# A change to a kernel

A Trainium2 kernel in raw Bass. Each change is traced through the code before it is run; then its result is given, and at the end why.

## The inputs

From the reference program:

~~~python
D_MODEL = 1024
BATCH = 1
SEQ = 512
DEPTH = 2
N_HEADS = 16
HEAD_DIM = 64
ATTN_WIDTH = N_HEADS * HEAD_DIM
DILATED_PATTERNS = ((128, 1), (512, 4), (2048, 16))
N_GROUPS = len(DILATED_PATTERNS)
FOX_Q_BLOCK = 128
ROT_DIM = HEAD_DIM // 4
ROPE_THETA = 500000.0
D_FF = -(-8 * D_MODEL // (3 * 256)) * 256
RMS_EPS = 1e-6
NEG_INF = -1e30
N_MIXERS = 2
N_A_LAYERS = (DEPTH + 1) // 2
N_B_LAYERS = DEPTH // 2
N_LRU = (DEPTH + 1) // 2
N_RET = DEPTH // 2
D_RNN = 3 * D_MODEL // 2
N_GATE_BLOCKS = 16
BLOCK_W = D_RNN // N_GATE_BLOCKS
CONV_W = 4
C_RG = 8.0
RET_HEADS = D_MODEL // 256
QK_HEAD = 256
V_HEAD = 2 * QK_HEAD
QK_DIM = RET_HEADS * QK_HEAD
V_DIM = RET_HEADS * V_HEAD
CHUNK = 128
ROPE_BASE = 10000.0
GN_EPS = 1e-5
_drawn_inputs = setup_inputs
def setup_inputs(seed=0):
    out = dict(first_inputs(seed))
    for name, value in second_inputs(seed + 1).items():
        if name != "x":
            out[name + "_2"] = value
    return out
def setup_inputs(seed=0):
    import zlib
    import numpy as np
    out = dict(_drawn_inputs(seed))
    spreads = {}
    factors = {'a_norm': 3.685, 'b_norm': 3.298, 'lru_b_a_2': 8.0, 'lru_b_x_2': 7.492}
    for name, (base, spread) in spreads.items():
        noise = np.random.default_rng([zlib.crc32(name.encode()), seed]).standard_normal(out[name].shape)
        drawn = base * np.exp(spread * noise) if base else spread * noise
        out[name] = __import__('jax').numpy.asarray(drawn.astype(out[name].dtype))
    for name, factor in factors.items():
        out[name] = (out[name] * factor).astype(out[name].dtype)
    return out
~~~

## The kernel

This version passes the check below. Parts that the changes do not touch are left out, as marked.

~~~python
from contextlib import ExitStack
import numpy as np
import concourse.bass as bass
from concourse import mybir
F32 = mybir.dt.float32
F32R = mybir.dt.float32r
ALU = mybir.AluOpType
ACT = mybir.ActivationFunctionType
AX = mybir.AxisListType
P = 128
T = 512
TB = T // P
D = 1024
DT = D // P
# ... lines 15 to 17 left out
LT = 12
# ... lines 19 to 23 left out
UNIT = 8 * P
# ... lines 25 to 32 left out
VEC = {}
# ... lines 34 to 37 left out
    VEC[_name] = _n
    _n += _count
NVEC = _n
IDENT, ONES, BAND, CLASS, NCST = 0, 128, 256, 512, 640
# ... lines 42 to 44 left out
def program(nc, ws, x, vec, cst, sel, turn_a, turn_r, decay, post1, out):
    with ExitStack() as ctx:
        def sem(name):
            return ctx.enter_context(nc.semaphore(name))
        top = [nc.sbuf_base + (-nc.sbuf_base) % 512]
        def sb(name, shape, dt=F32, at=None):
            size = int(np.prod(shape[1:])) * 4
            where = top[0] if at is None else at
            t = nc.alloc_sbuf_tensor_at(name, shape, dt, offset=where)
            if at is None:
                top[0] += size + (-size) % 32
            return t
        R = sb("R", [P, DT, T])
        operand_at = top[0]
        XH = sb("XH", [P, DT, T], F32R)
        XL = sb("XL", [P, DT, T], F32R)
# ... lines 61 to 64 left out
        VC = sb("VC", [P, NVEC])
        GV = sb("GV", [P, 2, DT])
        CST = sb("CST", [P, NCST])
        RB = sb("RB", [P, T + 16])
# ... lines 69 to 74 left out
        arena = top[0]
# ... lines 76 to 87 left out
        A_Q = a("A_Q", [P, 2, 4, T])
        keys_at = a.at
        A_K = a("A_K", [P, 2, 4, T])
# ... lines 91 to 135 left out
        B_W = a("B_W", [P, TB, NH])
        B_A = a("B_A", [P, TB, NH])
        B_L = a("B_L", [P, TB, NH])
# ... lines 139 to 162 stand in the diff
        R_QK = a("R_QK", [P, 4, T])
        R_V = a("R_V", [P, TB, T])
        R_G = a("R_G", [P, TB, T])
# ... lines 166 to 169 left out
        R_SG = sb("R_SG", [P, 2, T], at=squares_at)
        R_ST = a("R_ST", [P, 64])
        base_qk = arena + (-arena) % 512 + 2 * 16 * T * 4
        OUT = sb("OUT", [P, TB, D], at=base_qk)
        GAIN = sb("GAIN", [P, D], at=base_qk + 16384)
        R_T = [sb("R_T1", [P, 2, T], at=base_qk + 16384), sb("R_T2", [P, 2, T], at=base_qk + 16384 + 4096)]
        PS = ctx.enter_context(nc.psum_tensor("PS", [P, 8, 512], F32))
        ident = CST[:, IDENT:IDENT + P]
        ones = CST[:, ONES:ONES + P]
# ... lines 179 to 181 left out
        unit_used = sem("unit_used")
# ... lines 183 to 187 left out
        r_done = sem("r_done")
        x_hi, x_lo = sem("x_hi"), sem("x_lo")
        sq_mul, sq_sum = sem("sq_mul"), sem("sq_sum")
        stat_done, rb_var, rb_std, rb_ready = sem("stat_done"), sem("rb_var"), sem("rb_std"), sem("rb_ready")
# ... lines 192 to 206 left out
        xr_ready, xc_ready, conv_step, ch_ready, cl_ready = (
            sem("xr_ready"), sem("xc_ready"), sem("conv_step"), sem("ch_ready"), sem("cl_ready"))
        lg_ready, lsg_ready, lgs_ready = sem("lg_ready"), sem("lsg_ready"), sem("lgs_ready")
        ls_step, ls_exp, ls_ready = sem("ls_step"), sem("ls_exp"), sem("ls_ready")
        sig_done, ae_done, q_done, sqrt_done, xs_done, ix_done, bt_done, h_done, y_done = (
            sem("sig_done"), sem("ae_done"), sem("q_done"), sem("sqrt_done"), sem("xs_done"), sem("ix_done"),
            sem("bt_done"), sem("h_done"), sem("y_done"))
        lo_copied, post_mul = sem("lo_copied"), sem("post_mul")
# ... lines 215 to 319 left out
            return i == len(ITEMS_A[A_BODIES[m][1]]) - 1 or item(m, i + 1)[0] != item(m, i)[0]
        PROJECTED = [("q", 0, 0), ("q", 0, 1), ("f", 0, 0), ("k", 0, 0), ("k", 0, 1)] + [("v", 0, j) for j in range(4)]
        for c in (1, 2, 3):
# ... lines 323 to 328 stand in the diff
            ticks = []
            for i in range(lo, hi):
                ticks.append([entry for entry, there in (
# ... lines 332 to 335 left out
                if 2 <= i < B_ITEMS + 2:
                    ticks.append([("turned", i - 2, 1)])
# ... lines 338 to 346 left out
        def stat(m, kind, h, blocks):
            half, g = A_BODIES[m]
            row = 4 * (3 * half + g)
            if isinstance(blocks, slice):
                return A_ST[:, row + blocks.start:row + blocks.stop, 8 * kind + h]
            return A_ST[:, row + blocks, 8 * kind + h:8 * kind + h + 1]
        def rstd_col(g, b):
            return RB[:, T + 4 * g + b:T + 4 * g + b + 1]
        U = START
        PT0 = [0, 512, 896, 1152]
        rr_bn, gn_r = sem("rr_bn"), sem("gn_r")
        e_done, st_hi, sel_ready = sem("e_done"), sem("st_hi"), sem("sel_ready")
        gv_ready, post_sq, fold_step = sem("gv_ready"), sem("post_sq"), sem("fold_step")
        even_done, o_half, nl_step, pn_ready, rd_ready, gate_out = (
# ... lines 361 to 367 stand in the diff
            return 4 * (h % 2)
        body_banks = own_banks
        def rows_of(w, cols):
            return [ws[w + i].rearrange("p (k c) -> p k c", k=2)[:, :, cols:cols + 256] for i in range(2)]
        def source(u):
# ... lines 373 to 384 left out
            if U["BF"] <= u < U["BO"]:
                name, c, j = PROJECTED[u - U["BF"]]
                if name == "f":
                    return [ws[U["BF"]]]
                if name == "v":
                    return [ws[U["B"] + 12 * c + 8 + j]]
                return rows_of(U["B"] + 12 * (c // 2) + (4 if name == "k" else 0) + 2 * j, 256 * (c % 2))
            if U["BO"] <= u < U["F1"]:
                i = u - U["BO"]
                if i >= 6:
                    return [ws[U["BO"] + 4 * (i - 6) + 3]]
                d, i = divmod(i, 3)
# ... lines 397 to 403 stand in the diff
        block = ctx.enter_context(nc.Block())
        @block.sync
        def _(sp):
            sp.dma_start(CST[:, :], cst).then_inc(consts_in, 16)
            for i in range(2):
                columns = slice(T * i, T * i + T)
                sp.dma_start(XTOK[:, :, columns], x.rearrange("(b p) d -> p b d", p=P)[:, :, columns])\
                    .then_inc(x_half[i], 16)
            for u in range(UNITS):
                if u >= RING:
                    sp.wait_ge(unit_used, u - RING + 1)
# ... lines 415 to 425 left out
        def _(pe):
            def unit(u, kpair, hi, lo, bank, first, last, stationary, ready=None, free=None):
                s = u % RING
                pe.wait_ge(lo_ready, u + 1)
                for kk in range(2):
                    k = 2 * kpair + kk
                    if ready is not None:
                        ready(k)
                    for o in range(4):
                        if free is not None and first and kk == 0:
                            free(o)
                        if stationary:
                            cols = slice(kk * T + o * P, kk * T + (o + 1) * P)
                            pairs = [(WH[:, s, cols], hi[:, k, :]), (WH[:, s, cols], lo[:, k, :]),
                                     (WL[:, s, cols], hi[:, k, :])]
                        else:
                            cols = slice(kk * T, (kk + 1) * T)
                            xh, xl = stationary_x(hi, k, o), stationary_x(lo, k, o)
                            pairs = [(xh, WH[:, s, cols]), (xh, WL[:, s, cols]), (xl, WH[:, s, cols])]
                        for i, (l, r) in enumerate(pairs):
                            mm = pe.matmul(PS[:, bank + o, :], l, r, start=first and kk == 0 and i == 0,
                                           stop=last and kk == 1 and i == 2)
                mm.then_inc(unit_used, 1)
            def stationary_x(t, k, o):
                return t[:, k, o * P:(o + 1) * P]
            def group(u, kpairs, hi, lo, bank, stationary=True, ready=None, between=None, free=None):
                for j in range(kpairs):
                    unit(u + j, j, hi, lo, bank, j == 0, j == kpairs - 1, stationary, ready, free)
                    if between is not None and j in between:
                        between[j]()
# ... lines 456 to 463 left out
            def x_ready(v):
                def wait(k):
                    pe.wait_ge(x_hi, 8 * v + k + 1)
                    pe.wait_ge(x_lo, 8 * v + k + 1)
                return wait
# ... lines 469 to 717 left out
            def forget_projected():
# ... lines 719 to 735 left out
                ready = x_ready(4)
# ... lines 737 to 802 left out
            ready = x_ready(4)
            for d in range(2):
# ... lines 805 to 807 left out
                else:
                    pe.wait_ge(max_done, B_ITEMS)
                    pe.wait_ge(pt_copied, B_FROM + 2 * B_ITEMS)
                    pe.wait_ge(x_lo, 40)
                unit(u, 3, B_OH, B_OL, 0 if d else 4, True, True, True, ready)
            pe.wait_ge(r_done, 28)
            swiglu(1, 5, 3)
            def two_norms():
# ... lines 816 to 851 stand in the diff
                pe.wait_ge(cl_ready, LT + k + 1)
            def post_sums(a, b):
# ... lines 854 to 863 stand in the diff
                pe.wait_ge(ry_ready, 4 * h + 4)
                for j in range(4):
# ... lines 866 to 869 left out
            for h in range(RH):
                u = U["R"] + 12 * h
                own, other = own_banks(h), 4 - own_banks(h)
                group(u, 4, XH, XL, own, ready=x_ready(7),
                      between={1: lambda: outputs_turned(h - 1)} if h else {3: lambda: statistics(7, 6, (0,))})
# ... lines 875 to 909 left out
            group(U["RO"], 8, YH, YL, 0, stationary=False, ready=heads_ready,
                  between={1: lambda: outputs_turned(3), 4: residual_turned})
# ... lines 912 to 914 left out
        def _(act):
            halved = [0]
            def split(end):
                for u in range(halved[0], min(end, UNITS)):
                    s = u % RING
                    act.wait_ge(landed[s], LANDED[u])
                    nc.scalar.activation(WH[:, s, :], WR[:, s, :], ACT.Copy).then_inc(hi_ready, 1)
                halved[0] = max(halved[0], end)
            def build_x(v, version, gain, before, ks=range(DT)):
                for k in ks:
# ... lines 925 to 927 left out
                    nc.scalar.activation(XH[:, k, :], R[:, k, :], ACT.Copy,
                                         scale=VC[:, VEC[gain] + k:VEC[gain] + k + 1]).then_inc(x_hi, 1)
# ... lines 930 to 1015 left out
            def swiglu(layer, s):
                f, dn = U[f"F{layer}"], U[f"D{layer}"]
# ... lines 1018 to 1059 left out
            def forget(entry):
# ... lines 1061 to 1076 left out
                elif kind == "values" and qb == 3:
                    act.wait_ge(pv_done, A_ITEM0[6] + n + 1)
                    nc.scalar.activation(B_OH[:, p, :], PS[:, O_BANK, :], ACT.Copy).then_inc(x_hi, 1)
# ... lines 1080 to 1087 left out
                    forget_values(1, (0, 1, 2, 3), (g - 45) // 2)
            bo = U["BO"]
            for d in range(2):
# ... lines 1091 to 1099 stand in the diff
                nc.scalar.activation(XH[:, k, :], R[:, k, :], ACT.Copy, scale=GV[:, 1, k:k + 1]).then_inc(x_hi, 1)
            split(U["L"] + 8)
            act.wait_ge(rb_var, 6)
            nc.scalar.activation(RB[:, 0:T], RB[:, 0:T], ACT.Sqrt).then_inc(rb_std, 1)
# ... lines 1104 to 1177 stand in the diff
            act.wait_ge(post_mul, 8)
            act.dma_start(R_COS[:, :], turn_r[0]).then_inc(rotr_in, 16)
            act.dma_start(R_SIN[:, :], turn_r[1]).then_inc(rotr_in, 16)
            def outputs_high(h):
                for j in range(4):
                    act.wait_ge(yt_done, 4 * h + j + 1)
                    nc.scalar.activation(YH[:, 4 * h + j, :], PS[:, own_banks(h) + j, :], ACT.Copy)\
                        .then_inc(yh_ready, 1)
            for h in range(RH):
                u = U["R"] + 12 * h
# ... lines 1188 to 1190 left out
                else:
                    act.wait_ge(r_done, 56)
# ... lines 1193 to 1199 left out
                act.wait_ge(unit_used, u + 8)
                act.wait_ge(rb_ready, 8)
                act.wait_ge(rr_ready, 4 * h + 4)
                for b in range(TB):
# ... lines 1204 to 1207 left out
                    nc.scalar.activation(R_SG[:, b % 2, :], PS[:, other + b, :], ACT.Sigmoid,
                                         scale=rstd_col(0, b)).then_inc(rsg_ready, 1)
# ... lines 1210 to 1221 left out
                for b in range(TB):
                    if 4 * h + b >= 2:
                        act.wait_ge(ry_ready, 4 * h + b - 1)
                    nc.scalar.activation(R_SG[:, b % 2, :], PS[:, own + b, :], ACT.Identity,
                                         scale=R_ST[:, 12 + b:13 + b], bias=R_ST[:, 16 + b:17 + b])\
# ... lines 1227 to 1243 left out
        def _(pool):
# ... lines 1245 to 1280 left out
            def rotate(m, n):
                r, g = 8 * m + n, A_BODIES[m][1]
                dst = by_step((A_Q if n < 4 else A_K)[:, m % 2, n % 4, :], g)
# ... lines 1284 to 1333 left out
            for k in range(DT):
                pool.wait_ge(r_done, 32 + k + 1)
                first, n, m = SQS if k == 0 else SQT, 32 + 2 * k, 28 + 2 * k - 2
                second = L_X[:, 1, :] if k == 0 else L_X[:, 2, :]
# ... lines 1338 to 1341 left out
                nc.gpsimd.tensor_tensor(first[:, :], R[:, k, :], R[:, k, :], ALU.mult).then_inc(sq_mul, 1)
                pool.wait_ge(sq_mul, n + 1)
                nc.gpsimd.tensor_tensor(second, first[:, :], GV[:, 0, k:k + 1].to_broadcast([P, T]), ALU.mult)\
                    .then_inc(sq_mul, 1)
                if k:
# ... lines 1347 to 1370 stand in the diff
                    pair, i = divmod(j, 2)
                    pool.wait_ge(rr_step, 4 * h + 2 * pair + 2)
                    if h and j == 0:
                        pool.wait_ge(rs_done, 4 * h)
                    nc.gpsimd.tensor_tensor(R_QK[:, j, :], R_T[0][:, i, :], R_T[1][:, 1 - i, :],
                                            ALU.subtract if i == 0 else ALU.add).then_inc(rr_ready, 1)
        @block.vector
        def _(dve):
            tt, stt, ts = nc.vector.tensor_tensor, nc.vector.scalar_tensor_tensor, nc.vector.tensor_scalar
            lowered = [0]
            def split(end):
                for u in range(lowered[0], min(end, UNITS)):
                    s = u % RING
                    dve.wait_ge(hi_ready, u + 1)
                    tt(WL[:, s, :], WR[:, s, :], WH[:, s, :].bitcast(F32), ALU.subtract).then_inc(lo_ready, 1)
                lowered[0] = max(lowered[0], end)
            def x_low(v, gain, k):
                dve.wait_ge(x_hi, 8 * v + k + 1)
                dve.wait_ge(r_done, 8 * VERSION[v] + k + 1)
                stt(XL[:, k, :], R[:, k, :], VC[:, VEC[gain] + k:VEC[gain] + k + 1], XH[:, k, :].bitcast(F32),
                    ALU.mult, ALU.subtract).then_inc(x_lo, 1)
            VERSION = {0: 0, 2: 1, 3: 2, 5: 3, 6: 5, 7: 6}
            def r_inc(ins):
                ins.then_inc(r_done, 1)
            def variance(s, bank, width=T):
                dve.wait_ge(stat_done, s + 1)
                v = PS[:, bank:bank + 1 + (width > T), :].rearrange("p b t -> p (b t)")
                ts(RB[:, 0:width], v[:, 0:width], 1.0 / D, RMS_EPS, ALU.mult, ALU.add).then_inc(rb_var, 1)
# ... lines 1399 to 1402 left out
            def add_out(v, gain, end, unit_step, late=False, banks=(0, 4)):
                for d in range(2):
                    if d:
                        split(unit_step[1][1])
                    else:
                        split(unit_step[0][1])
                    dve.wait_ge(unit_used, end[d])
                    for k in range(4 * d, 4 * d + 4):
                        r_inc(tt(R[:, k, :], R[:, k, :], PS[:, banks[d] + k % 4, :], ALU.add))
                        if gain and k % 4 and not late:
                            x_low(v, gain, k - 1)
                    if gain and not late:
                        x_low(v, gain, 4 * d + 3)
                for k in range(DT if gain and late else 0):
                    x_low(v, gain, k)
# ... lines 1418 to 1677 left out
            def forget(entry):
# ... lines 1679 to 1712 left out
                elif kind == "values" and qb == 3:
                    dve.wait_ge(x_hi, 32 + p + 1)
                    tt(B_OL[:, p, :], PS[:, O_BANK, :], B_OH[:, p, :].bitcast(F32), ALU.subtract).then_inc(x_lo, 1)
            bo = U["BO"]
            for g in range(B_STEPS):
# ... lines 1718 to 1722 left out
                if g in (73, 75, 85, 87):
                    q = (g - 73) // 12 * 2 + (g - 73) // 2 % 2
                    if q % 2:
                        dve.wait_ge(unit_used, bo + 3 * (q // 2) + 3)
                    else:
                        dve.wait_ge(o_half, q // 2 + 1)
                    for i in range(2):
                        tt(R[:, 2 * q + i, :], R[:, 2 * q + i, :], PS[:, 2 * (q % 2) + i, :], ALU.add).then_inc(r_part, 1)
            dve.wait_ge(r_part, 16)
            for d in range(2):
                split(bo + 8 + 2 * d + 2)
                dve.wait_ge(unit_used, bo + 7 + d)
                for k in range(4 * d, 4 * d + 4):
                    r_inc(tt(R[:, k, :], R[:, k, :], PS[:, (4 if d == 0 else 0) + k % 4, :], ALU.add))
                    if k % 4:
# ... lines 1738 to 1744 stand in the diff
                ins.then_inc(ls_step, 1)
                dve.wait_ge(ls_step, count[0])
# ... lines 1747 to 1756 stand in the diff
            ts(L_X[:, 0, :], PS[:, 6, :], 1.0 / D, RMS_EPS, ALU.mult, ALU.add).then_inc(rb_var, 1)
            ts(RB[:, 0:T], PS[:, 7, :], 1.0 / D, None, ALU.mult).then_inc(fold_step, 1)
            dve.wait_ge(rb_var, 5)
# ... lines 1760 to 1774 stand in the diff
                lstep(stt(L_S[:, 3, :], L_S[:, 4, :], 2.0, L_S[:, 2, :], ALU.mult, ALU.subtract))
# ... lines 1776 to 1846 stand in the diff
                stt(L_O[:, k, :], L_O[:, k, :], VC[:, c:c + 1], RB[:, 0:T], ALU.mult, ALU.mult).then_inc(post_mul, 1)
                dve.wait_ge(post_mul, k + 1)
                r_inc(tt(R[:, k, :], R[:, k, :], L_O[:, k, :], ALU.add))
# ... lines 1850 to 1852 left out
            split(U["R"] + 8)
            variance(7, 6, T + 4)
            rstd(7, T + 4)
            dve.wait_ge(rotr_in, 32)
            tt(R_COS[:, :], R_COS[:, :], RB[:, 0:T], ALU.mult).then_inc(tab_ready, 1)
            tt(R_SIN[:, :], R_SIN[:, :], RB[:, 0:T], ALU.mult).then_inc(tab_ready, 1)
# ... lines 1859 to 1861 left out
            def outputs_low(h):
                for j in range(4):
                    dve.wait_ge(yt_done, 4 * h + j + 1)
                    dve.wait_ge(yh_ready, 4 * h + j + 1)
                    tt(YL[:, 4 * h + j, :], PS[:, own_banks(h) + j, :], YH[:, 4 * h + j, :].bitcast(F32),
                       ALU.subtract).then_inc(yl_ready, 1)
# ... lines 1868 to 1972 left out
def kernel(**inputs):
# ... lines 1974 to 1986 left out
    gates = np.zeros((4, 2, P, UNIT), f32)
    for j in range(4):
        for which, name in enumerate(("lru_w_a_2", "lru_w_x_2")):
# ... lines 1990 to 1999 left out
    ws = np.concatenate([
        units(a_in), units(v["a_w_out"][0]), units(gate_up(0)), units(v["ffn_w_down"][0]),
        forget, units(b_in), units(v["b_w_out"][0]), units(gate_up(1)), units(v["ffn_w_down"][1]),
        units(l_in), gates.reshape(8, P, UNIT), units(v["lru_w_out_2"][0]),
        units(r_in), units(v["ret_w_out_2"][0])])
# ... lines 2005 to 2023 left out
    args = [nc.dram_tensor(f"in_{k}", a.shape, F32, kind="ExternalInput").ap() for k, a in arrays.items()]
    shape = (T, D)
    args.append(nc.dram_tensor("out_0", shape, F32, kind="ExternalOutput").ap())
# ... lines 2027 to 2029 left out
~~~

## The check

Each version is built for the chip and then run in the instruction-level simulator with its race detector on. The run must end, and the outputs must be finite and agree with the reference within bounds. A version can fail by a data race, a semaphore race, a deadlock, NaN or inf, wrong values, a read of memory that it has not written, or a refusal by the build. The simulator fills memory that was never written with NaN and refuses most reads of bytes that still belong to an earlier tile.

## Change 1, to the kernel above

~~~diff
--- before.py
+++ after.py
@@ -139,24 +139,28 @@
         B_Z, B_NC, B_1 = [sb(name, [NH, T], at=scratch_at + 4 * T * i) for i, name in enumerate(("B_Z", "B_NC", "B_1"))]
         gates = nc.dram_tensor("gates", (NH, T), F32, kind="Internal").ap()
         a = Arena()
+        conv_at = a.at
         CH = a("CH", [P, LT, T], F32R)
         CL = a("CL", [P, LT, T], F32R)
-        L_G = a("L_G", [P, LT, T])
-        L_R = a("L_R", [P, 3, T])
-        L_I = a("L_I", [P, 3, T])
-        L_A = a("L_A", [P, 3, T])
-        L_E = a("L_E", [P, 3, T])
+        L_H = sb("L_H", [P, LT, T], at=conv_at)
+        L_W = sb("L_W", [P, LT, T], at=conv_at + 4 * LT * T)
+        rec_at = a.at
+        L_R, L_I, L_A = [], [], []
+        L_R.append(a("L_R0", [P, 3, T]))
+        L_I.append(a("L_I0", [P, 3, T]))
+        L_A.append(a("L_A0", [P, 3, T]))
+        L_XR = sb("L_XR", [P, 4, T + 4], at=a.at)
+        L_XC = sb("L_XC", [P, 4, T], at=a.at + 16 * (T + 4))
+        L_R.append(a("L_R1", [P, 3, T]))
+        L_I.append(a("L_I1", [P, 3, T]))
+        L_A.append(a("L_A1", [P, 3, T]))
+        L_G = a("L_G", [P, 4, T])
+        L_S = a("L_S", [P, 8, LT])
+        a.at = arena + (-arena) % 512 + 94 * 1024
         L_X = a("L_X", [P, 3, T])
-        L_S = a("L_S", [P, 8, LT])
-        tmp = arena + (-arena) % 512 + 4 * LT * T * 3
-        L_XR = sb("L_XR", [P, 2, T + 3 + 1], at=tmp)
-        L_XC = sb("L_XC", [P, 2, T], at=tmp + 4160)
-        L_SG = sb("L_SG", [P, 2, T], at=tmp + 4160 + 4096)
-        L_O = sb("L_O", [P, DT, T], at=tmp)
-        def pair_of(t, name, n):
-            return [t[:, :, :], sb(name, [P, 3, T], at=operand_at + 3 * T * 4 * n)[:, :, :]]
-        L_R2, L_I2, L_A2, L_E2 = [pair_of(t, name, n) for n, (t, name) in enumerate(
-            [(L_R, "L_RB"), (L_I, "L_IB"), (L_A, "L_AB"), (L_E, "L_EB")])]
+        L_SG = a("L_SG", [P, 4, T])
+        L_O = sb("L_O", [P, DT, T], at=rec_at)
+        L_SQ = sb("L_SQ", [P, DT, T], at=rec_at + 4 * DT * T)
         a = Arena()
         YH = a("YH", [P, 16, T], F32R)
         YL = a("YL", [P, 16, T], F32R)
@@ -323,6 +327,11 @@
             PROJECTED += [(name, c, j) for name in "qk" for j in range(2)]
             if c == 2:
                 PROJECTED += [("v", 1, j) for j in range(4)]
+        L_ORDER = [("x", j, i) for j in range(3) for i in range(4)] + [("gates", 0, i) for i in range(2)]
+        L_ORDER += [("g", 0, i) for i in range(4)] + [("gates", 1, i) for i in range(2)]
+        L_ORDER += [("g", 1, i) for i in range(2)] + [("gates", 2, i) for i in range(2)]
+        L_ORDER += [("g", 1, i) for i in range(2, 4)] + [("gates", 3, i) for i in range(2)]
+        L_ORDER += [("g", 2, i) for i in range(4)]
         B_STEPS, B_ITEMS = 88, 4 * DT
         B_SPOT = {}
         def forget_ticks(lo, hi):
@@ -361,7 +370,7 @@
             sem("even_done"), sem("o_half"), sem("nl_step"), sem("pn_ready"), sem("rd_ready"), sem("gate_out"))
         gate_in = [sem(f"gate_in{i}") for i in range(2)]
         front_done, front_used, v_half, r_part = sem("front_done"), sem("front_used"), sem("v_half"), sem("r_part")
-        z_step = sem("z_step")
+        z_step, gate_done = sem("z_step"), sem("gate_done")
         spread_ready, ms_ready, mg_step, w_diff, w_exp, w_ready = (
             sem("spread_ready"), sem("ms_ready"), sem("mg_step"), sem("w_diff"), sem("w_exp"), sem("w_ready"))
         def own_banks(h):
@@ -397,7 +406,14 @@
                 if i == 2:
                     return [ws[U["BO"] + 4 * d + 2]]
                 return rows_of(U["BO"] + 4 * d, 256 * i)
+            if U["L"] <= u < U["LO"]:
+                name, j, i = L_ORDER[u - U["L"]]
+                if name == "gates":
+                    return [ws[U["LG"] + 2 * j + i]]
+                return [ws[U["L"] + 8 * j + i + (4 if name == "g" else 0)]]
             return [ws[u]]
+        def at_l(name, j, i):
+            return U["L"] + L_ORDER.index((name, j, i))
         LANDED = []
         for u in range(UNITS):
             LANDED.append(16 * len(source(u)) + (LANDED[u - RING] if u >= RING else 0))
@@ -816,36 +832,56 @@
                 pe.wait_ge(sq_sum, 42)
                 pe.matmul(PS[:, 6, :], ones, SQS[:, :], start=True, stop=True).then_inc(stat_done, 1)
                 pe.matmul(PS[:, 7, :], ones, L_X[:, 1, :], start=True, stop=True).then_inc(stat_done, 1)
-            for j in range(3):
-                if j:
-                    pe.wait_ge(xr_ready, 4 * j)
-                group(U["L"] + 8 * j, 4, XH, XL, 0, ready=x_ready(6),
-                      between=None if j else {3: two_norms})
-                pe.wait_ge(rb_var, 6)
-                if j:
-                    pe.wait_ge(lg_ready, 4 * j)
-                group(U["L"] + 8 * j + 4, 4, XH, XL, 4)
-            pe.wait_ge(xr_ready, 12)
-            pe.wait_ge(lg_ready, 12)
-            for j in range(4):
+            def first_product(j):
+                def free(o):
+                    if j == 1 and o == 2:
+                        pe.wait_ge(rb_var, 6)
+                    if j == 2 and o == 0:
+                        pe.wait_ge(xr_ready, 4)
+                group(at_l("x", j, 0), 4, XH, XL, 4 * (j % 2), ready=None if j else x_ready(6),
+                      between=None if j else {3: two_norms}, free=free)
+            def gate_product(j, a, b):
+                if a == 0:
+                    if j:
+                        pe.wait_ge(lg_ready, 4 * j)
+                    else:
+                        pe.wait_ge(xr_ready, 12)
+                for i in range(a, b):
+                    unit(at_l("g", j, i), i, XH, XL, 0, i == 0, i == 3, True)
+            def block_products(j):
                 pe.wait_ge(ch_ready, 3 * j + 3)
                 pe.wait_ge(cl_ready, 3 * j + 3)
+                if j:
+                    pe.wait_ge(sig_done, 6 * j)
+                else:
+                    pe.wait_ge(xr_ready, 8)
                 for which in range(2):
-                    u = U["LG"] + 2 * j + which
+                    u = at_l("gates", j, which)
                     s = u % RING
                     pe.wait_ge(lo_ready, u + 1)
-                    if j:
-                        pe.wait_ge(sig_done, 6 * (j - 1) + 3 * which + 3)
                     for o in range(3):
+                        q = 3 * which + o
+                        if q >= 4:
+                            pe.wait_ge(sig_done, 6 * j + q - 3)
                         blocks = [(n, i) for n, (i, oo) in enumerate(GATE_BLOCKS) if oo == o]
                         for n, i in blocks:
                             cols = slice(n * P, (n + 1) * P)
-                            b = PS[:, 4 * which + o, :]
+                            b = PS[:, 4 + q % 4, :]
                             pe.matmul(b, WH[:, s, cols], CH[:, 3 * j + i, :], start=n == blocks[0][0], stop=False)
                             pe.matmul(b, WH[:, s, cols], CL[:, 3 * j + i, :], start=False, stop=False)
                             mm = pe.matmul(b, WL[:, s, cols], CH[:, 3 * j + i, :], start=False,
                                            stop=n == blocks[-1][0])
-                    mm.then_inc(unit_used, 1)
+                        mm.then_inc(unit_used if o == 2 else gate_done, 1)
+            for j in range(3):
+                first_product(j)
+            block_products(0)
+            gate_product(0, 0, 4)
+            block_products(1)
+            gate_product(1, 0, 2)
+            block_products(2)
+            gate_product(1, 2, 4)
+            block_products(3)
+            gate_product(2, 0, 4)
             pe.wait_ge(sig_done, 24)
             def recurrent(k):
                 pe.wait_ge(ch_ready, LT + k + 1)
@@ -854,10 +890,11 @@
                 pe.wait_ge(lo_copied, 1)
                 for k in range(a, b):
                     pe.wait_ge(post_sq, k + 1)
-                    mm = pe.matmul(PS[:, 0, :], ones, L_G[:, k, :], start=k == 0, stop=k == DT - 1)
+                    mm = pe.matmul(PS[:, 4, :], ones, L_SQ[:, k, :], start=k == 0, stop=k == DT - 1)
                 return mm
-            group(U["LO"], 6, CH, CL, 0, ready=recurrent)
-            group(U["LO"] + 6, 6, CH, CL, 4, between={3: lambda: post_sums(0, 4)})
+            group(U["LO"], 6, CH, CL, 4, ready=recurrent)
+            pe.wait_ge(lg_ready, 12)
+            group(U["LO"] + 6, 6, CH, CL, 0, between={3: lambda: post_sums(0, 4)})
             post_sums(4, 8).then_inc(stat_done, 1)
             def outputs_turned(h):
                 pe.wait_ge(rn_ready, 4 * h + 4)
@@ -1091,9 +1128,10 @@
                 split(bo + 8 + 2 * d + 2)
                 build_x(5, 3, "ffn1", bo, range(4 * d, 4 * d + 4))
             swiglu(1, 3)
-            split(U["D1"] + 26)
             act.wait_ge(gv_ready, 2)
             for k in range(DT):
+                if k == 4:
+                    split(U["D1"] + 26)
                 act.wait_ge(r_done, 32 + k + 1)
                 if k == 0:
                     act.wait_ge(unit_used, U["F1"] + 44)
@@ -1104,74 +1142,102 @@
             nc.scalar.activation(L_X[:, 0, :], L_X[:, 0, :], ACT.Sqrt).then_inc(rb_std, 1)
             act.wait_ge(ls_step, 1)
             nc.scalar.activation(L_S[:, 1, :], L_S[:, 0, :], ACT.Exp, scale=-1.0).then_inc(ls_exp, 1)
+            def last_tap(c):
+                act.wait_ge(xr_ready, c + 1)
+                if c >= 4:
+                    act.wait_ge(cl_ready, c - 3)
+                nc.scalar.activation(L_XC[:, c % 4, :], L_XR[:, c % 4, 3:T + 3], ACT.Identity,
+                                     scale=VC[:, VEC["conv3"] + c:VEC["conv3"] + c + 1],
+                                     bias=VC[:, VEC["conv_b"] + c:VEC["conv_b"] + c + 1]).then_inc(xc_ready, 1)
+            def conv_high(c):
+                act.wait_ge(conv_step, 3 * c + 3)
+                nc.scalar.activation(CH[:, c, :], L_XC[:, c % 4, :], ACT.Copy).then_inc(ch_ready, 1)
+            def gate_sigmoids(j):
+                for which, (dst, bias) in enumerate(((L_R[j % 2], "b_a"), (L_I[j % 2], "b_x"))):
+                    for o in range(3):
+                        q = 3 * which + o
+                        if o == 2:
+                            act.wait_ge(unit_used, at_l("gates", j, which) + 1)
+                        else:
+                            act.wait_ge(gate_done, 4 * j + 2 * which + o + 1)
+                        if j == 1 and q == 0:
+                            act.wait_ge(cl_ready, LT)
+                        if j >= 2 and q == 0:
+                            act.wait_ge(h_done, 3 * (j - 1))
+                        c = VEC[bias] + 3 * j + o
+                        nc.scalar.activation(dst[:, o, :], PS[:, 4 + q % 4, :], ACT.Sigmoid, bias=VC[:, c:c + 1])\
+                            .then_inc(sig_done, 1)
+            def decays(j):
+                act.wait_ge(ls_ready, 2)
+                act.wait_ge(sig_done, 6 * j + 3)
+                r, a = L_R[j % 2], L_A[j % 2]
+                for o in range(3):
+                    c = 3 * j + o
+                    nc.scalar.activation(a[:, o, :], r[:, o, :], ACT.Exp, scale=L_S[:, 5, c:c + 1]).then_inc(ae_done, 1)
+                act.wait_ge(ae_done, 6 * j + 3)
+                for o in range(3):
+                    c = 3 * j + o
+                    nc.scalar.activation(r[:, o, :], r[:, o, :], ACT.Tanh, scale=L_S[:, 7, c:c + 1]).then_inc(ae_done, 1)
+            def energy_root(j):
+                tiles = L_W[:, 3 * j:3 * j + 3, :]
+                act.wait_ge(q_done, j + 1)
+                nc.scalar.activation(tiles, tiles, ACT.Sqrt).then_inc(sqrt_done, 1)
+            def out_sigmoids(j):
+                for o in range(4):
+                    act.wait_ge(lg_ready, 4 * j + o + 1)
+                    if j:
+                        act.wait_ge(lgs_ready, 4 * j)
+                    nc.scalar.activation(L_SG[:, o, :], L_G[:, o, :], ACT.Sigmoid).then_inc(lsg_ready, 1)
+            def recurrent_high(j):
+                act.wait_ge(y_done, j + 1)
+                for c in range(4 * j, 4 * j + 4):
+                    nc.scalar.activation(CH[:, c, :], L_W[:, c, :], ACT.Copy).then_inc(ch_ready, 1)
+            u = U["L"]
             for j in range(3):
-                u = U["L"] + 8 * j
-                if j:
-                    split(u + 8)
+                last_tap(4 * j)
+                last_tap(4 * j + 1)
                 for o in range(4):
-                    c = 4 * j + o
-                    act.wait_ge(xr_ready, c + 1)
-                    if c >= 2:
-                        act.wait_ge(cl_ready, c - 1)
-                    nc.scalar.activation(L_XC[:, c % 2, :], L_XR[:, c % 2, 3:T + 3], ACT.Identity,
-                                         scale=VC[:, VEC["conv3"] + c:VEC["conv3"] + c + 1],
-                                         bias=VC[:, VEC["conv_b"] + c:VEC["conv_b"] + c + 1]).then_inc(xc_ready, 1)
-                    act.wait_ge(conv_step, 3 * c + 3)
-                    nc.scalar.activation(CH[:, c, :], L_XC[:, c % 2, :], ACT.Copy).then_inc(ch_ready, 1)
-                split(u + 12)
-                for o in range(4):
-                    c = 4 * j + o
-                    act.wait_ge(lg_ready, c + 1)
-                    if c >= 2:
-                        act.wait_ge(lgs_ready, c - 1)
-                    nc.scalar.activation(L_SG[:, c % 2, :], L_G[:, c, :], ACT.Sigmoid).then_inc(lsg_ready, 1)
-            act.wait_ge(ls_ready, 2)
-            for j in range(5):
-                i = j % 2
-                if j < 4:
-                    u = U["LG"] + 2 * j
-                    if j == 0:
-                        act.wait_ge(cl_ready, 12)
-                        act.wait_ge(lgs_ready, 12)
-                    if j >= 2:
-                        act.wait_ge(y_done, j - 1)
-                    for which, (dst, bias) in enumerate(((L_R2[i], "b_a"), (L_I2[i], "b_x"))):
-                        act.wait_ge(unit_used, u + which + 1)
-                        for o in range(3):
-                            c = VEC[bias] + 3 * j + o
-                            nc.scalar.activation(dst[:, o, :], PS[:, 4 * which + o, :], ACT.Sigmoid,
-                                                 bias=VC[:, c:c + 1]).then_inc(sig_done, 1)
-                    split(u + 6)
-                if j:
-                    act.wait_ge(q_done, j)
-                    nc.scalar.activation(L_E2[1 - i], L_E2[1 - i], ACT.Sqrt).then_inc(sqrt_done, 1)
-                if j < 4:
-                    act.wait_ge(sig_done, 6 * j + 3)
-                    if j >= 2:
-                        act.wait_ge(cl_ready, LT + 3 * (j - 1))
-                    for o in range(3):
-                        c = 3 * j + o
-                        nc.scalar.activation(L_A2[i][:, o, :], L_R2[i][:, o, :], ACT.Exp, scale=L_S[:, 5, c:c + 1])\
-                            .then_inc(ae_done, 1)
-                    act.wait_ge(ae_done, 6 * j + 3)
-                    for o in range(3):
-                        c = 3 * j + o
-                        nc.scalar.activation(L_R2[i][:, o, :], L_R2[i][:, o, :], ACT.Tanh, scale=L_S[:, 7, c:c + 1])\
-                            .then_inc(ae_done, 1)
-                else:
-                    split(U["LO"] + 5)
-                if j:
-                    act.wait_ge(y_done, j)
-                    for o in range(3):
-                        nc.scalar.activation(CH[:, 3 * (j - 1) + o, :], L_A2[1 - i][:, o, :], ACT.Copy)\
-                            .then_inc(ch_ready, 1)
+                    split(u + 4 * j + 9 + o)
+                    conv_high(4 * j + o)
+                    if o < 2:
+                        last_tap(4 * j + 2 + o)
+            split(u + 17)
+            gate_sigmoids(0)
+            decays(0)
+            split(u + 18)
+            energy_root(0)
+            split(u + 20)
+            out_sigmoids(0)
+            split(u + 22)
+            gate_sigmoids(1)
+            decays(1)
+            split(u + 24)
+            energy_root(1)
+            split(u + 25)
+            recurrent_high(0)
+            split(u + 26)
+            gate_sigmoids(2)
+            decays(2)
+            split(u + 28)
+            out_sigmoids(1)
+            energy_root(2)
+            split(u + 29)
+            recurrent_high(1)
+            split(u + 30)
+            gate_sigmoids(3)
+            decays(3)
+            split(u + 32)
+            energy_root(3)
+            split(u + 34)
+            out_sigmoids(2)
+            recurrent_high(2)
             split(U["LO"] + 10)
             for d in range(2):
                 act.wait_ge(unit_used, U["LO"] + 6 * (d + 1))
                 if d == 0:
-                    act.wait_ge(y_done, 4)
+                    act.wait_ge(cl_ready, 2 * LT)
                 for k in range(4 * d, 4 * d + 4):
-                    nc.scalar.activation(L_G[:, k, :], PS[:, k, :], ACT.Square).then_inc(post_sq, 1)
+                    nc.scalar.activation(L_SQ[:, k, :], PS[:, (k + 4) % 8, :], ACT.Square).then_inc(post_sq, 1)
                 split(U["LO"] + 16) if d == 0 else None
             root(6)
             build_x(7, 6, "pre1", U["R"])
@@ -1347,24 +1413,29 @@
                     nc.gpsimd.tensor_tensor(SQS[:, :], SQS[:, :], SQT[:, :], ALU.add).then_inc(sq_sum, 1)
                     pool.wait_ge(sq_mul, n + 2)
                     nc.gpsimd.tensor_tensor(L_X[:, 1, :], L_X[:, 1, :], L_X[:, 2, :], ALU.add).then_inc(sq_sum, 1)
-            for c in range(LT):
-                pool.wait_ge(lsg_ready, c + 1)
-                nc.gpsimd.tensor_tensor(L_G[:, c, :], L_G[:, c, :], L_SG[:, c % 2, :], ALU.mult).then_inc(lgs_ready, 1)
-            pool.wait_ge(cl_ready, 12)
-            pool.wait_ge(ch_ready, 12)
-            for j in range(4):
-                if j:
-                    pool.wait_ge(ix_done, j)
-                else:
-                    pool.wait_ge(lgs_ready, 12)
+            def out_gates(j):
+                for o in range(4):
+                    pool.wait_ge(lsg_ready, 4 * j + o + 1)
+                    nc.gpsimd.tensor_tensor(L_G[:, o, :], L_G[:, o, :], L_SG[:, o, :], ALU.mult).then_inc(lgs_ready, 1)
+            def recur(j):
                 tiles, i = slice(3 * j, 3 * j + 3), j % 2
-                nc.gpsimd.tensor_tensor(L_X[:, :, :], CH[:, tiles, :].bitcast(F32), CL[:, tiles, :].bitcast(F32),
+                pool.wait_ge(cl_ready, 3 * j + 3)
+                pool.wait_ge(unit_used, at_l("gates", j, 1) + 1)
+                nc.gpsimd.tensor_tensor(L_W[:, tiles, :], CH[:, tiles, :].bitcast(F32), CL[:, tiles, :].bitcast(F32),
                                         ALU.add).then_inc(xs_done, 1)
                 pool.wait_ge(xs_done, j + 1)
                 pool.wait_ge(sig_done, 6 * j + 6)
-                nc.gpsimd.tensor_tensor(L_I2[i], L_I2[i], L_X[:, :, :], ALU.mult).then_inc(ix_done, 1)
+                nc.gpsimd.tensor_tensor(L_I[i][:, :, :], L_I[i][:, :, :], L_W[:, tiles, :], ALU.mult).then_inc(ix_done, 1)
+                pool.wait_ge(ix_done, j + 1)
                 pool.wait_ge(ae_done, 6 * j + 3)
-                nc.gpsimd.tensor_tensor(L_E2[i], L_A2[i], L_A2[i], ALU.mult).then_inc(e_done, 1)
+                nc.gpsimd.tensor_tensor(L_W[:, tiles, :], L_A[i][:, :, :], L_A[i][:, :, :], ALU.mult).then_inc(e_done, 1)
+            recur(0)
+            out_gates(0)
+            recur(1)
+            recur(2)
+            out_gates(1)
+            recur(3)
+            out_gates(2)
             squares(7, R, residual(6), 6)
             for h in range(RH):
                 for j in range(4):
@@ -1738,7 +1809,19 @@
                         x_low(5, "ffn1", k - 1)
                 x_low(5, "ffn1", 4 * d + 3)
             dn = swiglu(1, 3)
-            add_out(None, None, (dn + 11, dn + 22), ((dn + 4, dn + 15), (dn + 15, dn + 26)))
+            def folded_low(k):
+                dve.wait_ge(x_hi, 48 + k + 1)
+                dve.wait_ge(r_done, 32 + k + 1)
+                stt(XL[:, k, :], R[:, k, :], GV[:, 1, k:k + 1], XH[:, k, :].bitcast(F32), ALU.mult, ALU.subtract)\
+                    .then_inc(x_lo, 1)
+            for d in range(2):
+                split(dn + (26 if d else 15))
+                dve.wait_ge(unit_used, dn + 11 * (d + 1))
+                for k in range(4 * d, 4 * d + 4):
+                    r_inc(tt(R[:, k, :], R[:, k, :], PS[:, k, :], ALU.add))
+                    if k % 4:
+                        folded_low(k - 1)
+                folded_low(4 * d + 3)
             count = [0]
             def lstep(ins):
                 count[0] += 1
@@ -1747,10 +1830,6 @@
             lam = VC[:, VEC["lam"]:VEC["lam"] + LT]
             nc.vector.memset(L_XR[:, :, 0:3], 0.0).then_inc(ls_ready, 1)
             dve.wait_ge(ls_ready, 1)
-            for k in range(DT):
-                dve.wait_ge(x_hi, 48 + k + 1)
-                stt(XL[:, k, :], R[:, k, :], GV[:, 1, k:k + 1], XH[:, k, :].bitcast(F32), ALU.mult, ALU.subtract)\
-                    .then_inc(x_lo, 1)
             lstep(stt(L_S[:, 0, :], lam, -1.0, lam, ALU.mult, ALU.max))
             split(U["L"] + 8)
             dve.wait_ge(stat_done, 6)
@@ -1760,15 +1839,13 @@
             dve.wait_ge(fold_step, 1)
             stt(RB[:, 0:T], L_X[:, 0, :], RMS_EPS, RB[:, 0:T], ALU.mult, ALU.add).then_inc(rb_var, 1)
             rstd(4)
-            def after_first_inputs():
+            def first_output():
                 dve.wait_ge(rb_std, 6)
                 nc.vector.reciprocal(L_X[:, 0, :], L_X[:, 0, :]).then_inc(rb_ready, 1)
                 dve.wait_ge(rb_ready, 6)
                 for k in range(DT):
                     c = VEC["final"] + k
                     r_inc(stt(R[:, k, :], R[:, k, :], VC[:, c:c + 1], L_X[:, 0, :], ALU.mult, ALU.mult))
-                dve.wait_ge(ls_exp, 1)
-                softplus()
             def softplus():
                 log1p_half(L_S[:, 1, :], L_S[:, 2, :], L_S[:, 3, :], L_S[:, 4, :], lstep)
                 lstep(ts(L_S[:, 2, :], lam, 0.0, None, ALU.min))
@@ -1776,71 +1853,105 @@
                 lstep(ts(L_S[:, 5, :], L_S[:, 3, :], -8.0, None, ALU.mult))
                 lstep(ts(L_S[:, 6, :], L_S[:, 3, :], -16.0, None, ALU.mult))
                 ts(L_S[:, 7, :], L_S[:, 3, :], 8.0, None, ALU.mult).then_inc(ls_ready, 1)
+            def first_inputs(j):
+                dve.wait_ge(unit_used, at_l("x", j, 3) + 1)
+                for o in range(4):
+                    c = 4 * j + o
+                    if j:
+                        dve.wait_ge(xc_ready, c - 3)
+                        dve.wait_ge(conv_step, 3 * (c - 3))
+                    tt(L_XR[:, c % 4, 3:T + 3], PS[:, 4 * (j % 2) + o, :], RB[:, 0:T], ALU.mult).then_inc(xr_ready, 1)
             def convolve(c):
                 for i in range(3):
                     dve.wait_ge(xc_ready, c + 1)
                     if i:
                         dve.wait_ge(conv_step, 3 * c + i)
                     w = VEC[f"conv{i}"] + c
-                    stt(L_XC[:, c % 2, :], L_XR[:, c % 2, i:i + T], VC[:, w:w + 1], L_XC[:, c % 2, :],
+                    stt(L_XC[:, c % 4, :], L_XR[:, c % 4, i:i + T], VC[:, w:w + 1], L_XC[:, c % 4, :],
                         ALU.mult, ALU.add).then_inc(conv_step, 1)
             def conv_low(c):
                 dve.wait_ge(ch_ready, c + 1)
-                tt(CL[:, c, :], L_XC[:, c % 2, :], CH[:, c, :].bitcast(F32), ALU.subtract).then_inc(cl_ready, 1)
+                tt(CL[:, c, :], L_XC[:, c % 4, :], CH[:, c, :].bitcast(F32), ALU.subtract).then_inc(cl_ready, 1)
+            def out_inputs(j):
+                dve.wait_ge(unit_used, at_l("g", j, 3) + 1)
+                if j:
+                    dve.wait_ge(y_done, j)
+                for o in range(4):
+                    tt(L_G[:, o, :], PS[:, o, :], RB[:, 0:T], ALU.mult).then_inc(lg_ready, 1)
+            def energy(j):
+                tiles = L_W[:, 3 * j:3 * j + 3, :]
+                dve.wait_ge(ae_done, 6 * j + 6)
+                dve.wait_ge(e_done, j + 1)
+                stt(tiles, tiles, 1.0, L_R[j % 2][:, :, :], ALU.add, ALU.mult).then_inc(q_done, 1)
+            def recur(j):
+                a, b = L_A[j % 2], L_I[j % 2]
+                dve.wait_ge(sqrt_done, j + 1)
+                tt(b[:, :, :], b[:, :, :], L_W[:, 3 * j:3 * j + 3, :], ALU.mult).then_inc(bt_done, 1)
+                dve.wait_ge(bt_done, j + 1)
+                for o in range(3):
+                    nc.vector.tensor_tensor_scan(L_H[:, 3 * j + o, :], a[:, o, :], b[:, o, :], 0.0, ALU.mult, ALU.add)\
+                        .then_inc(h_done, 1)
+            def outputs(j):
+                tiles = slice(4 * j, 4 * j + 4)
+                dve.wait_ge(h_done, 4 * j + 4)
+                dve.wait_ge(lgs_ready, 4 * j + 4)
+                tt(L_W[:, tiles, :], L_H[:, tiles, :], L_G[:, :, :], ALU.mult).then_inc(y_done, 1)
+            def outputs_lows(j):
+                for c in range(4 * j, 4 * j + 4):
+                    dve.wait_ge(ch_ready, LT + c + 1)
+                    tt(CL[:, c, :], L_W[:, c, :], CH[:, c, :].bitcast(F32), ALU.subtract).then_inc(cl_ready, 1)
+            u = U["L"]
             for j in range(3):
-                u = U["L"] + 8 * j
-                if j:
-                    split(u + 8)
-                dve.wait_ge(unit_used, u + 4)
+                first_inputs(j)
                 for o in range(4):
                     c = 4 * j + o
-                    tt(L_XR[:, c % 2, 3:T + 3], PS[:, o, :], RB[:, 0:T], ALU.mult).then_inc(xr_ready, 1)
+                    convolve(c)
+                    split(u + 9 + c)
                     if o:
-                        convolve(c - 1)
                         conv_low(c - 1)
-                convolve(4 * j + 3)
                 conv_low(4 * j + 3)
-                split(u + 12)
-                if j == 0:
-                    after_first_inputs()
-                dve.wait_ge(unit_used, u + 8)
-                for o in range(4):
-                    tt(L_G[:, 4 * j + o, :], PS[:, 4 + o, :], RB[:, 0:T], ALU.mult).then_inc(lg_ready, 1)
-            for j in range(5):
-                i = j % 2
-                if j < 4:
-                    split(U["LG"] + 2 * j + 6)
-                if j:
-                    dve.wait_ge(ix_done, j)
-                    dve.wait_ge(sqrt_done, j)
-                    tt(L_I2[1 - i], L_I2[1 - i], L_E2[1 - i], ALU.mult).then_inc(bt_done, 1)
-                    dve.wait_ge(bt_done, j)
-                    for o in range(3):
-                        nc.vector.tensor_tensor_scan(L_R2[1 - i][:, o, :], L_A2[1 - i][:, o, :], L_I2[1 - i][:, o, :],
-                                                     0.0, ALU.mult, ALU.add).then_inc(h_done, 1)
-                    dve.wait_ge(h_done, 3 * j)
-                    dve.wait_ge(lgs_ready, LT)
-                    tt(L_A2[1 - i], L_R2[1 - i], L_G[:, 3 * j - 3:3 * j, :], ALU.mult).then_inc(y_done, 1)
-                    if j == 4:
-                        split(U["LO"] + 5)
-                    for o in range(3):
-                        c = 3 * (j - 1) + o
-                        dve.wait_ge(ch_ready, LT + c + 1)
-                        tt(CL[:, c, :], L_A2[1 - i][:, o, :], CH[:, c, :].bitcast(F32), ALU.subtract)\
-                            .then_inc(cl_ready, 1)
-                if j < 4:
-                    dve.wait_ge(ae_done, 6 * j + 6)
-                    dve.wait_ge(e_done, j + 1)
-                    stt(L_E2[i], L_E2[i], 1.0, L_R2[i], ALU.add, ALU.mult).then_inc(q_done, 1)
+                if j == 1:
+                    dve.wait_ge(ls_exp, 1)
+                    softplus()
+            split(u + 17)
+            energy(0)
+            split(u + 18)
+            recur(0)
+            split(u + 20)
+            out_inputs(0)
+            split(u + 22)
+            energy(1)
+            split(u + 24)
+            recur(1)
+            split(u + 25)
+            outputs(0)
+            split(u + 26)
+            outputs_lows(0)
+            split(u + 28)
+            out_inputs(1)
+            energy(2)
+            split(u + 29)
+            recur(2)
+            split(u + 30)
+            outputs(1)
+            outputs_lows(1)
+            split(u + 32)
+            energy(3)
+            split(u + 33)
+            recur(3)
+            split(u + 34)
+            out_inputs(2)
+            first_output()
+            split(u + 36)
+            outputs(2)
+            outputs_lows(2)
             split(U["LO"] + 10)
             for k in range(DT):
-                if k == 0:
-                    dve.wait_ge(cl_ready, 2 * LT)
                 if k == 4:
                     split(U["LO"] + 16)
                 dve.wait_ge(post_sq, k + 1)
-                nc.vector.tensor_copy(L_O[:, k, :], PS[:, k, :]).then_inc(lo_copied, 1)
-            variance(6, 0)
+                nc.vector.tensor_copy(L_O[:, k, :], PS[:, (k + 4) % 8, :]).then_inc(lo_copied, 1)
+            variance(6, 4)
             rstd(6)
             for k in range(DT):
                 c = VEC["post0"] + k
~~~

### Trace

1. The hunks in order.
 - Buffers: L_H and L_W alias CH and CL. L_R, L_I and L_A become pairs in the arena, and L_XR/L_XC get four slots over pair 1. L_G and L_SG get four tiles, L_X moves to arena + 94 KiB, and L_SQ is new.
 - `L_ORDER` reorders the 32 units of U["L"]..U["LO"].
 - New semaphore `gate_done`.
 - `source` is remapped and `at_l` added.
 - PE: first products in banks 0-3, 4-7, 0-3; block products in 4-7; gate products in 0-3; the final two groups swap banks.
 - ACT: the split to D1+26 moves into the XH loop, and the whole recurrent part is rewritten.
 - Pool: `out_gates` and `recur`.
 - DVE: `folded_low` is merged into the residual add, and the recurrent part is rewritten.

2. Addresses, relative to the aligned arena. CH is 0-24576 and CL runs to 49152. L_R0, L_I0 and L_A0 end at 67584, and L_R1, L_I1 and L_A1 at 86016. L_G ends at 94208, L_S at 94592, L_X is 96256-102400, and L_SG ends at 110592. L_XR takes 4*516*4 = 8256 B and L_XC 8192 B, so they cover 67584-84032, inside pair 1. Can pair 1 be written while L_XC is live? `if j == 1 and q == 0: act.wait_ge(cl_ready, LT)` comes before the first write of L_R1, and cl_ready 12 follows the last read of L_XC. Closed. The tiles that define the arena's peak in other phases are left out, so a full space total cannot be formed.

3. Order of units. x takes 0-11, gates0 12-13, g0 14-17, gates1 18-19, g1 20-21, gates2 22-23, g1 24-25, gates3 26-27, g2 28-31. That is 32 units, the old 24 + 8. The PE calls run in this same order, and `source` returns L+8j+i, or +4 for g, as the old layout had it. Closed.

4. Can unit L overwrite banks 2-3 before the residual add for k = 2, 3 reads them? x_lo 49 does not cover those reads. Unit L needs `lo_ready` L+1, and DVE provides it in `split(dn + 26)` with d = 1, after `folded_low(3)` has waited for r_done 36. Closed. Banks 4 and 5 of product 1 follow x_lo 56. Banks 6 and 7 wait for rb_var 6, which follows both reads of the statistics.

5. Convolution, first trip. DVE gives xr_ready 1-4. ACT does taps 0 and 1, then split(L+9), conv_high(0) at conv_step 3, and tap 2. DVE does convolve(0), split(L+9), convolve(1), split(L+10), conv_low(0). Each needs only earlier work of the other engine. L_XR reuse waits for `xc_ready, c - 3` and `conv_step, 3 * (c - 3)`; L_XC reuse waits for `cl_ready, c - 3`. Closed for c = 4.

6. What does each split require? The load of unit u is issued after `sp.wait_ge(unit_used, u - RING + 1)`, and `act.wait_ge(landed[s], LANDED[u])` guards the ACT half. So split(e) needs unit_used e - RING. The value of RING is left out, but it can be bounded.
 - Lower bound, from ACT code the change keeps: `split(U["LO"] + 16) if d == 0` runs before `build_x(7, ...)`. R is LO+12, and its first unit needs that x. So LO+16 - RING must not exceed LO+12, which gives RING >= 4.
 - Upper bound: WR, WH and WL each hold 1024 four-byte columns per slot (`kk * T + T` with kk = 1), and WL lies on the bytes of WR, so 8192 B per slot. R, XH, XL, CST and RB take 16384 + 32768 + 2560 + 2112 B, and this arena 110592 B, together 164416 B. The Trainium skill (SBUF) puts trn2 at 224 KiB active per partition, 229376 B. The rest is 64960 B, of which the DMA scratch takes 16 KiB; the about 48,500 B left are less than six slots. Hence RING is 4 or 5 in any version that fits.

7. Convolution, middle trip j = 1. ACT splits L+13 to L+16. With RING 4 these need unit_used up to L+12, which is the end of first product 2. That product waits for xr_ready 4, already given. No cycle.

8. Last trip, j = 2. ACT's line is `split(u + 4 * j + 9 + o)`, so the ends are L+17, L+18, L+19 and L+20. DVE's `split(u + 9 + c)` gives the same for c = 8..11. Can PE advance far enough? block_products(0) has ch_ready 3, cl_ready 3 and xr_ready 8. Its which = 0 part uses q = 0, 1, 2 with no sigmoid wait and raises unit_used to L+13. Thus split(L+17) passes at RING 4.

9. Now which = 1, unit L+13. o = 0 is q = 3 and runs. o = 1 is q = 4 and meets `if q >= 4: pe.wait_ge(sig_done, 6 * j + q - 3)`, that is sig_done >= 1. The unit's `unit_used` increment comes only at o == 2, so unit_used stays at L+13 until sig_done reaches 1 and then 2.

10. Who raises sig_done? Only `gate_sigmoids`. Its first call, `gate_sigmoids(0)`, is on ACT after the three convolution trips. ACT is still in trip 2 at o = 1: `split(u + 18)` needs the raw data of unit L+17. With RING 4, sync issues that load after unit_used L+14. PE waits for ACT, ACT waits for the load, and the load waits for PE.

11. Does RING 5 escape? split(L+18) then needs L+13 and passes. At o = 2, split(L+19) converts unit L+18, whose load needs unit_used L+14. The same cycle closes one trip later. Even RING 6 would stop at split(L+20). Could a split done earlier have covered these units? `halved[0]` is at 16 after trip 1, so no. The later `split(u + 17)`, placed just before the sigmoids, has nothing left to do.

12. Remaining places. gate_done reaches four per j, and ACT's index 4j + 2*which + o + 1 agrees. CL tiles overwritten through L_W wait for unit_used of gates (j, 1) in Pool's `recur`. L_H over CH follows those products through ix_done's effect on L_I, via e_done, q_done and sqrt_done. L_G reuse waits for `y_done, j`. Every output group waits for h_done 4j+4. Nothing here fails before step 10.

13. The three-way wait depends on no timing: program order on PE and ACT plus the ring rule force it for either possible RING. Races or wrong numbers later in the kernel would not be reached. A build refusal for space cannot be shown from the printed tiles. The forecast is a hang in the last convolution trip, with PE stopped at sig_done 1.

Verdict before the run: it deadlocks (chance of passing: 4 in 100).

### Result

The version deadlocked.

~~~text
DeadlockException: Deadlock detected!
simulate(): machine quiescent with 50 timeline(s) still parked — deadlock:
  core 0 I-14183: parked on SemWait { wait: SyncWait { sync_type: semaphore, id: 103, ant_name: Some("landed3"), wait_mode: sem_ge_imm, wait_value: Some(1040), wait_reg: None }, receive_overhead_ns: 8 }
  core 0 I-15407: parked on SemWait { wait: SyncWait { sync_type: semaphore, id: 107, ant_name: Some("unit_used"), wait_mode: sem_ge_imm, wait_value: Some(259), wait_reg: None }, receive_overhead_ns: 35 }
  core 0 I-18010: parked on SemWait { wait: SyncWait { sync_type: semaphore, id: 105, ant_name: Some("hi_ready"), wait_mode: sem_ge_imm, wait_value: Some(264), wait_reg: None }, receive_overhead_ns: 7 }
[cut]
~~~

## Trying a fix

Steps 9 to 11, with RING 5: `landed3`, `hi_ready` 264 and `unit_used` 259 all concern unit 263, L+18. The last trip must stop at `split(u + 17)` on both engines. Likewise, DVE's `split(u + 30)` and `split(u + 36)` precede outputs that `recurrent_high` awaits before ACT splits those units.

~~~diff
--- before.py
+++ after.py
@@ -1198,5 +1198,5 @@
                 last_tap(4 * j + 1)
                 for o in range(4):
-                    split(u + 4 * j + 9 + o)
+                    split(u + min(4 * j + 9 + o, 17))
                     conv_high(4 * j + o)
                     if o < 2:
@@ -1222,5 +1222,5 @@
             out_sigmoids(1)
             energy_root(2)
-            split(u + 29)
+            split(u + 30)
             recurrent_high(1)
             split(u + 30)
@@ -1229,5 +1229,5 @@
             split(u + 32)
             energy_root(3)
-            split(u + 34)
+            split(u + 36)
             out_sigmoids(2)
             recurrent_high(2)
@@ -1907,5 +1907,5 @@
                     c = 4 * j + o
                     convolve(c)
-                    split(u + 9 + c)
+                    split(u + min(9 + c, 17))
                     if o:
                         conv_low(c - 1)
~~~

`split(u + 17)` needs only `unit_used` L+12, the end of the first products, so ACT reaches `gate_sigmoids(0)`. The later ACT ends 30 and 36 need L+25 and L+31, which PE reaches with units already split and `lg_ready` 8. Tiles and counts stay unchanged. The risk is a race or a further ordering fault in the rewritten part, none of which has run past this trip. Chance of passing: 82 in 100.

The patched version passed the check.

The patched version passed; it was not run on a chip. The patch cures the fault: ACT reaches `gate_sigmoids(0)` before it needs the load of L+18. The try's "must stop at `split(u + 17)`" is stricter than the fault requires: a cap of 18 would need only unit_used L+13, which the first gate unit gives without a sigmoid wait. The ends 30 and 36 on ACT follow from the code, and no run tested them alone; reordering DVE's splits would serve too.

## Why change 1 failed

The rule that decides the case is the ring rule in sync's `sp.wait_ge(unit_used, u - RING + 1)`: a split may not need an increment that depends on later work of the engine that runs it. Before the change the gate units of j = 0 and 1 were split by `split(u + 12)` in the last product trip, and those of j = 2 and 3 by `split(u + 6)` after the sigmoids of j = 0 and 1. Each half of the products had three banks of its own, so no unit's end waited for its own sigmoids.

The two later cycles have another rule: where DVE splits a unit before it gives an output, ACT must convert that unit before it waits for the output. In the failing version `recurrent_high(1)` waits for y_done 2 ahead of ACT's `split(u + 30)`, and `recurrent_high(2)` for y_done 3 with ACT split only to u + 34.

A chip would hang as well (not run): the Trainium skill on debugging hangs names unsatisfiable semaphore waits as a cause.

The trace in hindsight. The forecast of a deadlock was right, and by the real cause. Steps 8 to 11 decided it, with the RING 5 case of step 11 being the one that occurred.

Recounted: 8192 B per slot, the 164416 B total, the 64960 B rest, the split ends L+17 to L+20 and the sig_done thresholds all hold.

In step 11, "one trip later" should read one pass of the inner loop later, at o = 2 of the same trip, and the `halved[0]` of 16 there means L+16.

Step 6 could only bound RING, since its value is left out; the message fixes it at 5. That unit 263 is L+18 takes `U["L"]` as 245, which no printed line gives. PE's wait on sig_done is not among the printed lines of the message, so it rests on the code. Step 12 ends with "Nothing here fails before step 10" and missed the two later cycles between ACT's and DVE's splits. The first run stopped before the aliased buffers that step 12 closes; the patched version ran through them and passed.

To carry over. When weight conversion is interleaved with other work on an in-order engine, check each `split(e)`: unit_used e - RING must be reachable without any increment that depends on later work of the same engine. Count separately the unit whose `unit_used` increment sits behind a bank-reuse wait. Where two engines split the same units, compare the order of their splits against the results that they exchange.
